# A change to a kernel

A Trainium2 kernel in Tile. Each change is traced through the code before it is run; then its result is given, and at the end why.

## The reference

~~~python
import jax, jax.numpy as jnp
from jax import lax
import numpy as np
D_MODEL = 1024
BATCH = 1
SEQ = 512
DEPTH = 2
N_MIXERS = 2
GLA_HEADS = 4
GLA_KEY_DIM = D_MODEL // 2
GLA_VAL_DIM = D_MODEL
GLA_HEAD_K = GLA_KEY_DIM // GLA_HEADS
GLA_HEAD_V = GLA_VAL_DIM // GLA_HEADS
GLA_GATE_RANK = 16
GLA_GATE_TAU = 16.0
GLA_CHUNK = 64
GLA_IN_DIM = 2 * GLA_KEY_DIM + 2 * GLA_VAL_DIM + GLA_GATE_RANK
SC_WIDTH = D_MODEL
CONV_WIDTH = 3
D_FF = ((8 * D_MODEL // 3 + 255) // 256) * 256
N_GLA = (DEPTH + 1) // 2
N_SC = DEPTH // 2
RMS_EPS = 1e-6
kernel_name = "hybrid_gla_shortconv_convffn"
def rmsnorm(x, g):
    x32 = x.astype(jnp.float32)
    y = x32 * lax.rsqrt(jnp.mean(x32 * x32, axis=-1, keepdims=True) + RMS_EPS)
    return y.astype(x.dtype) * g
def causal_dwconv(x, w):
    T = x.shape[1]
    K = w.shape[1]
    xp = jnp.pad(x, ((0, 0), (K - 1, 0), (0, 0)))
    y = xp[:, 0:T] * w[:, 0]
    for j in range(1, K):
        y = y + xp[:, j:j + T] * w[:, j]
    return y
def to_chunks(t, n_heads, head_dim):
    B, T, _ = t.shape
    n = T // GLA_CHUNK
    return t.reshape(B, n, GLA_CHUNK, n_heads, head_dim).transpose(0, 3, 1, 2, 4)
def gla_mixer(h, w_in, w_gate_up, b_gate, head_norm_g, w_out):
    B, T, _ = h.shape
    proj = h @ w_in
    s1 = GLA_KEY_DIM
    s2 = 2 * GLA_KEY_DIM
    s3 = s2 + GLA_VAL_DIM
    s4 = s3 + GLA_VAL_DIM
    q, k, v, g, a_low = proj[..., :s1], proj[..., s1:s2], proj[..., s2:s3], proj[..., s3:s4], proj[..., s4:]
    log_a = jax.nn.log_sigmoid((a_low @ w_gate_up + b_gate).astype(jnp.float32)) / GLA_GATE_TAU
    qc = to_chunks(q.astype(jnp.float32) * (GLA_HEAD_K ** -0.5), GLA_HEADS, GLA_HEAD_K)
    kc = to_chunks(k.astype(jnp.float32), GLA_HEADS, GLA_HEAD_K)
    vc = to_chunks(v.astype(jnp.float32), GLA_HEADS, GLA_HEAD_V)
    lc = to_chunks(log_a, GLA_HEADS, GLA_HEAD_K)
    bcum = jnp.cumsum(lc, axis=3)
    b_last = bcum[..., -1, :]
    q_in = qc * jnp.exp(bcum)
    k_in = kc * jnp.exp(-bcum)
    mask = jnp.tril(jnp.ones((GLA_CHUNK, GLA_CHUNK), dtype=bool))
    scores = jnp.where(mask, jnp.einsum('bhncd,bhnsd->bhncs', q_in, k_in), 0.0)
    o_intra = jnp.einsum('bhncs,bhnse->bhnce', scores, vc)
    k_dec = kc * jnp.exp(b_last[..., None, :] - bcum)
    chunk_kv = jnp.einsum('bhncd,bhnce->bhnde', k_dec, vc)
    def step(S, inp):
        q_n, kv_n, dec_n = inp
        o_n = jnp.einsum('bhcd,bhde->bhce', q_n, S)
        S = dec_n[..., None] * S + kv_n
        return S, o_n
    S0 = jnp.zeros((B, GLA_HEADS, GLA_HEAD_K, GLA_HEAD_V), jnp.float32)
    xs = (q_in.transpose(2, 0, 1, 3, 4), chunk_kv.transpose(2, 0, 1, 3, 4), jnp.exp(b_last).transpose(2, 0, 1, 3))
    _, o_inter = lax.scan(step, S0, xs)
    o = o_intra + o_inter.transpose(1, 2, 0, 3, 4)
    o = o.transpose(0, 2, 3, 1, 4).reshape(B, T, GLA_HEADS, GLA_HEAD_V)
    o = o * lax.rsqrt(jnp.mean(o * o, axis=-1, keepdims=True) + RMS_EPS)
    o = o.astype(h.dtype) * head_norm_g
    o = o.reshape(B, T, GLA_VAL_DIM) * jax.nn.silu(g)
    return o @ w_out
def short_conv_mixer(h, w_in, conv_w, w_out):
    proj = h @ w_in
    b, c, u = proj[..., :SC_WIDTH], proj[..., SC_WIDTH:2 * SC_WIDTH], proj[..., 2 * SC_WIDTH:]
    y = b * causal_dwconv(c * u, conv_w)
    return y @ w_out
def conv_ffn(h, w_up, conv_w, w_down):
    up = causal_dwconv(h @ w_up, conv_w)
    a, u = up[..., :D_FF], up[..., D_FF:]
    return (jax.nn.silu(a) * u) @ w_down
def setup_inputs(seed: int = 0) -> dict:
    key = jax.random.key(seed)
    ks = jax.random.split(key, 16)
    f32 = jnp.float32
    out_scale = (2.0 * DEPTH) ** -0.5
    nrm = lambda k, shape, s: jax.random.normal(k, shape, f32) * s
    return {
        "x": nrm(ks[0], (BATCH, SEQ, D_MODEL), 1.0),
        "norm_mix_g": 1.0 + nrm(ks[1], (DEPTH, D_MODEL), 0.02),
        "norm_ffn_g": 1.0 + nrm(ks[2], (DEPTH, D_MODEL), 0.02),
        "gla_w_in": nrm(ks[3], (N_GLA, D_MODEL, GLA_IN_DIM), D_MODEL ** -0.5),
        "gla_w_gate_up": nrm(ks[4], (N_GLA, GLA_GATE_RANK, GLA_KEY_DIM), GLA_GATE_RANK ** -0.5),
        "gla_b_gate": nrm(ks[5], (N_GLA, GLA_KEY_DIM), 0.1),
        "gla_head_norm_g": 1.0 + nrm(ks[6], (N_GLA, GLA_HEADS, GLA_HEAD_V), 0.02),
        "gla_w_out": nrm(ks[7], (N_GLA, GLA_VAL_DIM, D_MODEL), GLA_VAL_DIM ** -0.5 * out_scale),
        "sc_w_in": nrm(ks[8], (N_SC, D_MODEL, 3 * SC_WIDTH), D_MODEL ** -0.5),
        "sc_conv_w": nrm(ks[9], (N_SC, SC_WIDTH, CONV_WIDTH), CONV_WIDTH ** -0.5),
        "sc_w_out": nrm(ks[10], (N_SC, SC_WIDTH, D_MODEL), SC_WIDTH ** -0.5 * out_scale),
        "ffn_w_up": nrm(ks[11], (DEPTH, D_MODEL, 2 * D_FF), D_MODEL ** -0.5),
        "ffn_conv_w": nrm(ks[12], (DEPTH, 2 * D_FF, CONV_WIDTH), CONV_WIDTH ** -0.5),
        "ffn_w_down": nrm(ks[13], (DEPTH, D_FF, D_MODEL), D_FF ** -0.5 * out_scale),
        "final_norm_g": 1.0 + nrm(ks[14], (D_MODEL,), 0.02),
    }
def reference(x, norm_mix_g, norm_ffn_g, gla_w_in, gla_w_gate_up, gla_b_gate, gla_head_norm_g, gla_w_out,
              sc_w_in, sc_conv_w, sc_w_out, ffn_w_up, ffn_conv_w, ffn_w_down, final_norm_g):
    for i in range(DEPTH):
        h = rmsnorm(x, norm_mix_g[i])
        j = i // N_MIXERS
        if i % N_MIXERS == 0:
            x = x + gla_mixer(h, gla_w_in[j], gla_w_gate_up[j], gla_b_gate[j], gla_head_norm_g[j], gla_w_out[j])
        else:
            x = x + short_conv_mixer(h, sc_w_in[j], sc_conv_w[j], sc_w_out[j])
        h = rmsnorm(x, norm_ffn_g[i])
        x = x + conv_ffn(h, ffn_w_up[i], ffn_conv_w[i], ffn_w_down[i])
    return rmsnorm(x, final_norm_g)
_drawn_inputs = setup_inputs
def setup_inputs(seed=0):
    import zlib
    import numpy as np
    out = dict(_drawn_inputs(seed))
    spreads = {}
    factors = {'norm_ffn_g': 4.559, 'gla_b_gate': 3.547, 'gla_head_norm_g': 7.6, 'final_norm_g': 2.878}
    for name, (base, spread) in spreads.items():
        noise = np.random.default_rng([zlib.crc32(name.encode()), seed]).standard_normal(out[name].shape)
        drawn = base * np.exp(spread * noise) if base else spread * noise
        out[name] = __import__('jax').numpy.asarray(drawn.astype(out[name].dtype))
    for name, factor in factors.items():
        out[name] = (out[name] * factor).astype(out[name].dtype)
    return out
~~~

## The kernel

This version passes the check below. Lines that stand in the diff are not repeated here, as marked.

~~~python
from contextlib import ExitStack
import numpy as np
import concourse.bass as bass
import concourse.tile as tile
from concourse import mybir
from concourse._compat import with_exitstack
from concourse.masks import make_identity
F32 = mybir.dt.float32
F32R = mybir.dt.float32r
AF = mybir.ActivationFunctionType
ALU = mybir.AluOpType
P = 128
T = 512
D = 1024
KD = D // P
DFF = 2816
NFF = DFF // P
NH = 4
DV = 256
CH = 64
NPAIR = T // P
EPS = 1e-6
UNIT = 1024
DOWN_CUTS = ((0, 8), (8, 16), (16, 22))
@with_exitstack
def trunk_kernel(ctx, tc, xT, w_qk, w_v, w_g, w_al, w_up_gate, b_gate, w_go, w_sc, w_so, w_up, w_dn,
                 vecs, sc_cw, ff_cw, out):
    nc = tc.nc
    V, S, G, PE = nc.vector, nc.scalar, nc.gpsimd, nc.tensor
    const = ctx.enter_context(tc.tile_pool(name="const", bufs=1))
    wraw = ctx.enter_context(tc.tile_pool(name="wraw", bufs=4))
    wsp = ctx.enter_context(tc.tile_pool(name="wsp", bufs=3))
    work = ctx.enter_context(tc.tile_pool(name="work", bufs=2))
    big = ctx.enter_context(tc.tile_pool(name="big", bufs=1))
# ... lines 35 to 110 stand in the diff
        for i, (a, b) in enumerate(terms):
            a, b = (b, a) if w_moving else (a, b)
            PE.matmul(out, lhsT=a, rhs=b, start=first and i == 0, stop=last and i == 2)
    def group(name, xs, nunits=1):
# ... lines 115 to 394 stand in the diff
    a = {k: np.asarray(v) for k, v in inputs.items()}
    lay = np.ascontiguousarray
    def cols(w):
        k, n = w.shape[0] // P, w.shape[1] // P
        return lay(w.reshape(k, P, n, P).transpose(2, 1, 0, 3).reshape(n, P, k * P))
    def per_channel(g):
# ... lines 401 to 407 stand in the diff
        a["norm_mix_g"][0], a["norm_ffn_g"][0], a["norm_mix_g"][1], a["norm_ffn_g"][1],
        a["final_norm_g"], a["gla_head_norm_g"][0].reshape(-1))], axis=1)
    ins = {
        "xT": lay(a["x"][0].T).reshape(KD, P, T),
        "w_qk": cols(wi[:, :1024]),
        "w_v": lay(wv),
        "w_g": cols(wi[:, 2048:3072]),
        "w_al": lay(wi[:, 3072:].reshape(KD, P, 16).transpose(1, 0, 2)),
        "w_up_gate": lay(a["gla_w_gate_up"][0]),
        "b_gate": lay(a["gla_b_gate"]),
        "w_go": cols(a["gla_w_out"][0]),
        "w_sc": lay(sc),
        "w_so": cols(a["sc_w_out"][0]),
        "w_up": lay(up),
        "w_dn": np.stack([cols(w) for w in a["ffn_w_down"]]),
        "vecs": lay(vecs),
        "sc_cw": lay(a["sc_conv_w"][0].reshape(KD, P, 3).transpose(1, 0, 2)),
        "ff_cw": lay(a["ffn_conv_w"].reshape(2, 2 * NFF, P, 3).transpose(2, 0, 1, 3)),
    }
    nc = _bacc.Bacc("TRN2", target_bir_lowering=False, num_devices=1)
    arrays, args = {}, []
    for name, arr in ins.items():
        arrays[f"in_{name}"] = arr
        args.append(nc.dram_tensor(f"in_{name}", arr.shape, mybir.dt.from_np(arr.dtype), kind="ExternalInput").ap())
    args.append(nc.dram_tensor("out_0", (KD, P, T), F32, kind="ExternalOutput").ap())
    with tile.TileContext(nc) as tc:
        trunk_kernel(tc, *args)
    r = _run(nc, [arrays], core_ids=[0])
    o = r.results[0]["out_0"]
    return lay(o.reshape(D, T).T).reshape(1, T, D)
~~~

## The check

Each version is built for the chip and then run in the instruction-level simulator with its race detector on. The run must end, and the outputs must be finite and agree with the reference within bounds. A version can fail by a data race, a semaphore race, a deadlock, NaN or inf, wrong values, a read of memory that it has not written, or a refusal by the build. The simulator fills memory that was never written with NaN and refuses most reads of bytes that still belong to an earlier tile. Tile gives a tile its slot at its first write; tiles of one tag take their slots in the order in which the code first writes them, while other ready work may be reordered; a deadlock over slots is found when the kernel is built.

## Change 1, to the kernel above

~~~diff
--- before.py
+++ after.py
@@ -35,76 +35,115 @@
     psp = ctx.enter_context(tc.tile_pool(name="psp", bufs=8, space=bass.MemoryType.PSUM))
     def ps(name):
         return psp.tile([P, T], F32, tag="ps", name=name)
-    def wk(name, shape=(P, T), dt=F32, bufs=2):
-        return work.tile(list(shape), dt, tag=name, name=name, bufs=bufs)
+    def wk(name, shape=(P, T), dt=F32, bufs=2, tag=None):
+        return work.tile(list(shape), dt, tag=tag or name, name=name, bufs=bufs)
     def bt(tag, name, shape=(P, T), dt=F32):
         return big.tile(list(shape), dt, tag=tag, name=name)
-    x = []
-    for k in range(KD):
-        xk = const.tile([P, T], F32, name=f"x{k}")
-        nc.sync.dma_start(xk, xT[k])
-        x.append(xk)
-    vec = const.tile([P, 6 * KD], F32, name="vec")
-    nc.scalar.dma_start(vec, vecs)
-    col = lambda i, k: vec[:, i * KD + k:i * KD + k + 1]
-    alw = const.tile([P, KD, 16], F32, name="alw")
-    nc.scalar.dma_start(alw, w_al)
-    wup = bt("b20h", "wup", (33, T))
-    G.memset(wup, 0.0)
-    nc.scalar.dma_start(wup[0:16, :], w_up_gate)
-    nc.scalar.dma_start(wup[32:33, :], b_gate)
-    sccw = const.tile([P, KD, 3], F32, name="sccw")
-    nc.scalar.dma_start(sccw, sc_cw)
-    ffcw = const.tile([P, 2, 2 * NFF, 3], F32, name="ffcw")
-    nc.scalar.dma_start(ffcw, ff_cw)
-    ident = const.tile([P, P], F32, name="ident")
-    make_identity(nc, ident)
+    epst = const.tile([P, 1], F32, name="epst")
+    G.memset(epst, EPS)
     ones = const.tile([P, P], F32, name="ones")
     G.memset(ones, 1.0)
-    causal = const.tile([P, P], F32, name="causal")
-    G.affine_select(out=causal, in_=ones, compare_op=ALU.is_ge, fill=0.0, base=0,
-                    pattern=[[1, P]], channel_multiplier=-1)
-    tri = const.tile([P, P], F32, name="tri")
-    G.memset(tri, 1.0 / 16.0)
-    G.affine_select(out=tri, in_=tri, compare_op=ALU.is_ge, fill=0.0, base=0,
-                    pattern=[[1, P]], channel_multiplier=-1)
-    G.memset(tri[0:CH, CH:P], 0.0)
-    epst = const.tile([P, 1], F32, name="epst")
-    G.memset(epst, EPS)
+    warm = bt("b21h", "warm", (P, T), F32R)
+    G.memset(warm.bitcast(F32), 0.0)
+    sink = ps("warm")
+    for _ in range(8):
+        PE.matmul(sink, lhsT=warm[:, 0:P], rhs=warm, start=True, stop=True)
+    warm_act = const.tile([P, 1], F32, name="warm_act")
+    S.activation(warm_act, epst, AF.Sqrt)
     class Weights:
-        def __init__(self, units):
-            self.units, self.raw, self.split, self.nl, self.ns = units, {}, {}, 0, 0
+        def __init__(self):
+            self.units, self.raw, self.split, self.hold = [], {}, {}, {}
+            self.nl = self.ns = self.ng = 0
         def load(self):
             if self.nl < len(self.units):
                 src = self.units[self.nl]
                 r = wraw.tile([P, UNIT], F32, tag="wraw", name=f"wr{self.nl}")
                 n = src.shape[1]
-                nc.sync.dma_start(r[:, :n], src)
+                step = UNIT // 2 if self.nl < 2 else UNIT
+                for c in range(0, n, step):
+                    nc.sync.dma_start(r[:, c:min(c + step, n)], src[:, c:min(c + step, n)])
                 self.raw[self.nl] = r[:, :n]
                 self.nl += 1
         def part(self):
             if self.ns < len(self.units):
+                tiles = self.hold.pop(self.ns, lambda: None)()
                 r = self.raw.pop(self.ns)
                 n = r.shape[1]
-                h = wsp.tile([P, UNIT], F32R, tag="wh", name=f"wh{self.ns}")
-                l = wsp.tile([P, UNIT], F32R, tag="wl", name=f"wl{self.ns}")
-                S.copy(h[:, :n], r)
-                V.tensor_sub(l[:, :n], r, h[:, :n].bitcast(F32))
-                self.split[self.ns] = (h[:, :n], l[:, :n])
+                whole = 8 <= self.ns < 16
+                step = UNIT // 2 if self.ns < 2 or tiles else UNIT
+                if not tiles:
+                    h = wsp.tile([P, UNIT], F32R, tag="wh", name=f"wh{self.ns}")
+                    l = wsp.tile([P, UNIT], F32R, tag="wl", name=f"wl{self.ns}")
+                blocks = []
+                for i, c in enumerate(range(0, n, step)):
+                    e = min(c + step, n)
+                    hh, ll = tiles[i] if tiles else (h[:, c:e], l[:, c:e])
+                    hh, ll = hh[:, :e - c], ll[:, :e - c]
+                    S.copy(hh, r[:, c:e])
+                    V.tensor_sub(ll, r[:, c:e], hh.bitcast(F32))
+                    blocks += [(hh[:, b:b + P], ll[:, b:b + P]) for b in range(0, e - c, P)]
+                self.split[self.ns] = (h, l) if whole else blocks
                 self.ns += 1
-        def get(self, i):
+        def take(self):
             self.load()
             self.part()
-            return self.split.pop(i)
-    units = [w_qk[i] for i in range(8)] + [w_v[i] for i in range(8)] + [w_g[i] for i in range(8)]
-    units += [w_go[i] for i in range(8)]
+            self.ng += 1
+            return self.split.pop(self.ng - 1)
+    W = Weights()
+    W.units += [w_qk[i] for i in range(8)] + [w_v[i] for i in range(8)] + [w_g[i] for i in range(8)]
+    W.units += [w_go[i] for i in range(8)]
     def ff_units(l):
         u = [w_up[l, j] for j in range(2 * NFF)]
         return u + [w_dn[l, m][:, a * P:b * P] for m in range(KD) for a, b in DOWN_CUTS]
-    units += ff_units(0) + [w_sc[i] for i in range(3 * KD)] + [w_so[i] for i in range(KD)] + ff_units(1)
-    W = Weights(units)
-    nextu = iter(range(len(units)))
-    take = lambda: W.get(next(nextu))
+    W.units += ff_units(0) + [w_sc[i] for i in range(3 * KD)] + [w_so[i] for i in range(KD)] + ff_units(1)
+    take = W.take
+    vec = const.tile([P, 6 * KD], F32, name="vec")
+    nc.scalar.dma_start(vec, vecs)
+    col = lambda i, k: vec[:, i * KD + k:i * KD + k + 1]
+    x = [const.tile([P, T], F32, name=f"x{k}") for k in range(KD)]
+    alw = const.tile([P, KD, 16], F32, name="alw")
+    nc.sync.dma_start(x[0], xT[0])
+    W.load()
+    nc.sync.dma_start(x[1], xT[1])
+    W.load()
+    nc.sync.dma_start(x[2], xT[2])
+    nc.scalar.dma_start(alw, w_al)
+    for k in range(3, KD):
+        nc.sync.dma_start(x[k], xT[k])
+    W.load()
+    W.load()
+    zraw = bt("b6l", "zraw")
+    G.memset(zraw, 0.0)
+    for g in range(4):
+        nc.scalar.dma_start(zraw[32 * g + 1:32 * g + 17, :], w_up_gate)
+    for g in range(2):
+        nc.scalar.dma_start(zraw[32 * g:32 * g + 1, :], b_gate)
+    sccw = const.tile([P, KD, 3], F32, name="sccw")
+    nc.scalar.dma_start(sccw, sc_cw)
+    ffcw = const.tile([P, 2, 2 * NFF, 3], F32, name="ffcw")
+    nc.scalar.dma_start(ffcw, ff_cw)
+    als = [bt(f"b5{hl}", f"als{hl}", (P, 4, P), F32R) for hl in "hl"]
+    for t in als:
+        G.memset(t.bitcast(F32), 0.0)
+    ident = const.tile([P, P], F32, name="ident")
+    make_identity(nc, ident)
+    onesr = const.tile([P, P], F32R, name="onesr")
+    V.tensor_copy(onesr, ones)
+    causal = const.tile([P, P], F32, name="causal")
+    G.affine_select(out=causal, in_=ones, compare_op=ALU.is_ge, fill=0.0, base=0,
+                    pattern=[[1, P]], channel_multiplier=-1)
+    mid = const.tile([P, P + 1], F32, name="mid")
+    G.memset(mid, 0.0)
+    G.memset(mid[0:CH, 0:CH], -1.0 / 16.0)
+    G.affine_select(out=mid[0:CH, 0:CH], in_=mid[0:CH, 0:CH], compare_op=ALU.is_gt, fill=0.0, base=0,
+                    pattern=[[-1, CH]], channel_multiplier=1)
+    G.memset(mid[CH:P, CH:P], 1.0 / 16.0)
+    G.affine_select(out=mid[CH:P, CH:P], in_=mid[CH:P, CH:P], compare_op=ALU.is_ge, fill=0.0, base=0,
+                    pattern=[[1, CH]], channel_multiplier=-1)
+    G.memset(mid[0:CH, P:P + 1], 1.0 / 16.0)
+    sms = [bt(f"b20{i}", f"sm{i}", (P, NPAIR, P)) for i in "hl"]
+    for t in sms:
+        G.memset(t, 0.0)
     def mm3(out, wparts, xparts, first, last, w_moving=False):
         (wh, wl), (xh, xl) = wparts, xparts
         terms = ((wh, xh), (wh, xl), (wl, xh)) if not w_moving else ((wh, xh), (wl, xh), (wh, xl))
@@ -115,280 +154,376 @@
         out = ps(name)
         k = 0
         for _ in range(nunits):
-            h, l = take()
-            for b in range(h.shape[1] // P):
-                c = slice(b * P, (b + 1) * P)
-                mm3(out, (h[:, c], l[:, c]), xs[k], k == 0, k == len(xs) - 1)
+            for w in take():
+                mm3(out, w, xs[k], k == 0, k == len(xs) - 1)
                 k += 1
         assert k == len(xs)
         return out
-    def split_to(src, hname, lname, pool_tag):
-        h = big.tile([P, T], F32R, tag=f"{pool_tag}h", name=hname)
-        l = big.tile([P, T], F32R, tag=f"{pool_tag}l", name=lname)
+    def split_to(src, name, tag):
+        h = bt(f"{tag}h", f"{name}h", (P, T), F32R)
+        l = bt(f"{tag}l", f"{name}l", (P, T), F32R)
         S.copy(h, src)
         V.tensor_sub(l, src, h.bitcast(F32))
         return h, l
     xparts = [None] * KD
     acc = [None]
-    def norm_in(k, gi):
+    def norm_parts(k, gi):
+        h = bt(f"x{k}h", f"xh{k}", (P, T), F32R)
+        l = bt(f"x{k}l", f"xl{k}", (P, T), F32R)
+        S.activation(h, x[k], AF.Copy, scale=col(gi, k))
+        V.scalar_tensor_tensor(l, x[k], col(gi, k), h.bitcast(F32), op0=ALU.mult, op1=ALU.subtract)
+        xparts[k] = (h, l)
+    def norm_squares(k):
         if k == 0:
             acc[0] = wk("acc", bufs=1)
-        if gi is not None:
-            h = big.tile([P, T], F32R, tag=f"x{k}h", name=f"xh{k}")
-            l = big.tile([P, T], F32R, tag=f"x{k}l", name=f"xl{k}")
-            S.activation(h, x[k], AF.Copy, scale=col(gi, k))
-            V.scalar_tensor_tensor(l, x[k], col(gi, k), h.bitcast(F32), op0=ALU.mult, op1=ALU.subtract)
-            xparts[k] = (h, l)
-        if k == 0:
             S.activation(acc[0], x[k], AF.Square)
         else:
             sq = wk("sq")
             S.activation(sq, x[k], AF.Square)
             V.tensor_add(acc[0], acc[0], sq)
-    def bcast_rows(rt, n):
-        dg = wk("sq", (P, n, P))
-        V.tensor_tensor(dg, ident.unsqueeze(1).to_broadcast([P, n, P]),
-                        rt.unsqueeze(2).to_broadcast([P, n, P]), ALU.mult)
+    def inv_rms(ss, n, cnt, name):
+        rt = wk(name, (P, n))
+        S.activation(rt, ss, AF.Sqrt, bias=epst, scale=1.0 / cnt)
+        V.reciprocal(rt, rt)
+        return rt
+    def token_sums(sq, n=NPAIR):
+        pt = ps("sums")
+        for t in range(n):
+            PE.matmul(pt[:, t:t + 1], lhsT=sq[:, t * P:(t + 1) * P], rhs=ones[:, 0:1], start=True, stop=True)
+        return pt[:, 0:n]
+    def diag_parts(rt):
+        rh = wk("rh", (P, NPAIR), F32R)
+        V.tensor_copy(rh, rt)
+        rl = wk("rl", (P, NPAIR))
+        V.tensor_sub(rl, rt, rh.bitcast(F32))
+        dg = []
+        for part in (rh.bitcast(F32), rl):
+            d = wk("dg", (P, NPAIR, P), F32R, tag="sq")
+            V.tensor_tensor(d, ident.unsqueeze(1).to_broadcast([P, NPAIR, P]),
+                            part.unsqueeze(2).to_broadcast([P, NPAIR, P]), ALU.mult)
+            dg.append(d)
+        return dg
+    def bcast_rows(dg):
         o = ps("rbc")
-        PE.matmul(o, lhsT=ones, rhs=dg.rearrange("p a b -> p (a b)"), start=True, stop=True)
+        for i, d in enumerate(dg):
+            PE.matmul(o, lhsT=onesr, rhs=d.rearrange("p a b -> p (a b)"), start=i == 0, stop=i == 1)
         return o
-    def inv_rms(ss, n, cnt, name):
-        sd = wk(name + "sd", (P, n))
-        S.activation(sd, ss, AF.Sqrt, bias=epst, scale=1.0 / cnt)
-        rt = wk(name + "rt", (P, n))
-        V.reciprocal(rt, sd)
-        return rt
-    def norm_scale():
-        pt = ps("ssq")
-        for t in range(NPAIR):
-            PE.matmul(pt[:, t:t + 1], lhsT=acc[0][:, t * P:(t + 1) * P], rhs=ones[:, 0:1],
-                      start=True, stop=True)
-        rt = inv_rms(pt[:, 0:NPAIR], NPAIR, D, "n")
-        o = bcast_rows(rt, NPAIR)
+    def norm_stats():
+        rt = inv_rms(token_sums(acc[0]), NPAIR, D, "rt")
+        return rt, diag_parts(rt)
+    def norm_rows(dg):
         r = wk("r", bufs=1)
-        S.copy(r, o)
-        return r, rt
+        S.copy(r, bcast_rows(dg))
+        return r
     def conv3(u, cw, name):
         c = wk(name)
         S.activation(c, u, AF.Copy, scale=cw[:, 2:3])
         V.scalar_tensor_tensor(c[:, 1:], u[:, :T - 1], cw[:, 1:2], c[:, 1:], op0=ALU.mult, op1=ALU.add)
         V.scalar_tensor_tensor(c[:, 2:], u[:, :T - 2], cw[:, 0:1], c[:, 2:], op0=ALU.mult, op1=ALU.add)
         return c
-    for _ in range(4):
-        W.load()
-    alh = wsp.tile([P, KD, P], F32R, tag="wh", name="alh")
-    all_ = wsp.tile([P, KD, P], F32R, tag="wl", name="all_")
-    G.memset(alh.bitcast(F32), 0.0)
-    G.memset(all_.bitcast(F32), 0.0)
-    S.copy(alh[:, :, 0:16], alw)
-    V.tensor_sub(all_[:, :, 0:16], alw, alh[:, :, 0:16].bitcast(F32))
-    for k in range(KD):
-        norm_in(k, 0)
-        if k in (2, 4):
-            W.part()
+    norm_parts(0, 0)
+    W.part()
+    norm_parts(1, 0)
+    W.part()
+    for i, t in enumerate(als):
+        ks = slice(4 * i, 4 * i + 4)
+        S.copy(t[:, :, 1:17], alw[:, ks])
+        V.tensor_sub(t[:, :, 97:113], alw[:, ks], t[:, :, 1:17].bitcast(F32))
+        for c in (33, 65):
+            V.tensor_copy(t[:, :, c:c + 16], t[:, :, 1:17].bitcast(F32))
+    for k in range(2, KD):
+        norm_parts(k, 0)
+    wq = [take(), take()]
+    q_ps = [ps("q0"), ps("q1")]
     al_ps = ps("al")
     for k in range(KD):
-        mm3(al_ps, (alh[:, k], all_[:, k]), xparts[k], k == 0, k == KD - 1)
-    q_ps = [group(f"q{h}", xparts) for h in range(2)]
-    r, rt = norm_scale()
-    al = bt("b20l", "al", (33, T))
-    G.memset(al, 1.0)
-    V.tensor_mul(al[0:32, :], al_ps[0:32, :], r[0:32, :])
+        for h in range(2):
+            mm3(q_ps[h], wq[h][k], xparts[k], k == 0, k == KD - 1)
+        for i in range(2):
+            PE.matmul(al_ps, lhsT=als[k // 4][:, k % 4], rhs=xparts[k][i], start=k == 0 and i == 0,
+                      stop=k == KD - 1 and i == 1)
+    for k in range(KD):
+        norm_squares(k)
+    q_ps.append(group("q2", xparts))
+    rt, dg = norm_stats()
+    q_ps.append(group("q3", xparts))
+    r = norm_rows(dg)
+    qs, ks = [], []
+    def key_head(h):
+        kp = group(f"k{h}", xparts)
+        kt = bt(f"b{18 + h // 2}{'hl'[h % 2]}", f"ks{h}")
+        V.tensor_mul(kt, kp, r)
+        ks.append(kt)
+    al = bt("b6h", "al")
+    V.tensor_mul(al, al_ps, r)
+    alr = bt("b21h", "alr", (P, T), F32R)
+    S.copy(alr, al)
+    V.tensor_sub(alr[64:96], al[64:96], alr[64:96].bitcast(F32))
+    for g in range(2):
+        G.memset(alr[32 * g:32 * g + 1].bitcast(F32), 1.0)
+    zw = bt("b21l", "zw", (P, T), F32R)
+    S.copy(zw, zraw)
+    V.tensor_sub(zw[32:64], zraw[32:64], zw[32:64].bitcast(F32))
+    for h in range(NH):
+        qt = bt(f"b{16 + h // 2}{'hl'[h % 2]}", f"qs{h}")
+        V.scalar_tensor_tensor(qt, q_ps[h], float(P) ** -0.5, r, op0=ALU.mult, op1=ALU.mult)
+        qs.append(qt)
+    key_head(0)
     lsig = []
     for t in range(NPAIR):
         z = ps("z")
-        PE.matmul(z, lhsT=al[:, t * P:(t + 1) * P], rhs=wup, start=True, stop=True)
-        za = wk("u", bufs=3)
+        PE.matmul(z, lhsT=alr[:, t * P:(t + 1) * P], rhs=zw, start=True, stop=True)
         ls = bt(f"b{t // 2}{'hl'[t % 2]}", f"lsig{t}")
         V.tensor_single_scalar(ls, z, 0.0, op=ALU.min)
+        za = wk("u", bufs=3)
         V.scalar_tensor_tensor(za, ls, 2.0, z, op0=ALU.mult, op1=ALU.subtract)
         S.activation(za, za, AF.Exp)
         S.activation(za, za, AF.Ln, bias=1.0)
         V.tensor_sub(ls, ls, za)
         lsig.append(ls)
-    q_ps += [group(f"q{h}", xparts) for h in range(2, NH)]
-    qs, ks = [], []
-    for h in range(NH):
-        qt = bt(f"b{2 + h // 2}{'hl'[h % 2]}", f"qs{h}")
-        V.scalar_tensor_tensor(qt, q_ps[h], float(P) ** -0.5, r, op0=ALU.mult, op1=ALU.mult)
-        qs.append(qt)
-    for h in range(NH):
-        kp = group(f"k{h}", xparts)
-        kt = bt(f"b{4 + h // 2}{'hl'[h % 2]}", f"ks{h}")
-        V.tensor_mul(kt, kp, r)
-        ks.append(kt)
+    for h in range(1, NH):
+        key_head(h)
+    wst = [None] * NH
+    def decays(h):
+        w = wk("wst", (P, NPAIR, 2), bufs=4)
+        wst[h] = wk("wsum", (P, NPAIR), bufs=4)
+        for i in range(2):
+            bc = ps("bc")
+            for b in range(2):
+                PE.matmul(bc[:, b * (P + 1):(b + 1) * (P + 1)], lhsT=lsig[2 * i + b][:, h * P:(h + 1) * P],
+                          rhs=mid, start=True, stop=True)
+            b3 = bc[:, 0:2 * (P + 1)].rearrange("p (a b) -> p a b", b=P + 1)
+            V.tensor_copy(w[:, 2 * i:2 * i + 2, :], b3[:, :, P - 1:P + 1])
+            for src, sign in ((qs[h], 1.0), (ks[h], -1.0)):
+                e = wk("e", (P, 2, P), tag="c0" if sign > 0 else "c1")
+                S.activation(e, b3[:, :, 0:P], AF.Exp, scale=sign)
+                s = src[:, 2 * i * P:2 * (i + 1) * P]
+                V.tensor_mul(s, s, e.rearrange("p a b -> p (a b)"))
+        V.tensor_add(wst[h][:, 0:3], w[:, 0:3, 0], w[:, 1:4, 1])
+        S.activation(wst[h][:, 0:3], wst[h][:, 0:3], AF.Exp)
     v = [[bt(f"b{8 + t}{n}", f"v{t}{n}") for n in "hl"] for t in range(NPAIR)]
-    for n in range(2):
-        vps = [ps(f"v{n}_{t}") for t in range(NPAIR)]
-        for u in range(4):
-            h, l = take()
-            for b in range(2):
-                k = 2 * u + b
-                c = slice(b * T, (b + 1) * T)
-                for t in range(NPAIR):
-                    ts = slice(t * P, (t + 1) * P)
-                    xh, xl = xparts[k]
-                    mm3(vps[t], (h[:, c], l[:, c]), (xh[:, ts], xl[:, ts]), k == 0, k == KD - 1, w_moving=True)
-        for t in range(NPAIR):
-            S.activation(v[t][n], vps[t], AF.Copy, scale=rt[:, t:t + 1])
-    yo = []
+    vps = [None] * NPAIR
+    def v_unit(n, u):
+        if u == 0:
+            vps[:] = [ps(f"v{n}_{t}") for t in range(NPAIR)]
+        wh, wl = take()
+        for b in range(2):
+            k = 2 * u + b
+            c = slice(b * T, (b + 1) * T)
+            for t in range(NPAIR):
+                xh, xl = xparts[k]
+                ts = slice(t * P, (t + 1) * P)
+                mm3(vps[t], (wh[:, c], wl[:, c]), (xh[:, ts], xl[:, ts]), k == 0, k == KD - 1, w_moving=True)
+        if u == 3:
+            for t in range(NPAIR):
+                S.activation(v[t][n], vps[t], AF.Copy, scale=rt[:, t:t + 1])
+    kdt, st, sm = [None] * NH, [None] * NH, [None] * NH
+    yo, hss = [None] * 2 * NH, [None] * NH
+    def head_scores(h):
+        sp = ps("sc")
+        kt_ps = ps("kt")
+        for p in range(NPAIR):
+            c = slice(p * P, (p + 1) * P)
+            PE.matmul(sp[:, c], lhsT=ks[h][:, c], rhs=qs[h][:, c], start=True, stop=True)
+        for p in range(NPAIR - 1):
+            c = slice(p * P, (p + 1) * P)
+            PE.transpose(kt_ps[:, c], ks[h][:, c], ident)
+        sm[h] = sms[h % 2]
+        V.copy_predicated(sm[h], causal.bitcast(mybir.dt.uint32).unsqueeze(1).to_broadcast([P, NPAIR, P]),
+                          sp.rearrange("p (a b) -> p a b", b=P))
+        kdt[h] = bt(f"b2{'hl'[h % 2]}", f"kdt{h}", (P, 3 * P))
+        S.copy(kdt[h], kt_ps[:, :3 * P])
+    def head_states(h):
+        hl = "hl"[h % 2]
+        a, b = bt(f"b3{hl}", f"sta{h}", (P, 2, DV)), bt(f"b4{hl}", f"stb{h}", (P, DV))
+        st[h] = [a[:, 0], a[:, 1], b]
+        kva, kvb = ps("kva"), ps("kvb")
+        for p, kv in enumerate((kva[:, 0:DV], kva[:, DV:2 * DV], kvb[:, 0:DV])):
+            PE.matmul(kv, lhsT=kdt[h][:, p * P:(p + 1) * P],
+                      rhs=v[p][h // 2][:, (h % 2) * DV:(h % 2 + 1) * DV], start=True, stop=True)
+            if p:
+                V.tensor_add(st[h][p], st[h][p - 1], kv)
+            S.activation(st[h][p], st[h][p] if p else kv, AF.Copy, scale=wst[h][:, p:p + 1])
+    sqs = [None] * NH
+    def head_out(h):
+        sqs[h] = bt(f"b7{'hl'[h % 2]}", f"sqs{h}")
+        for e in range(2):
+            op = ps("o")
+            for p in range(NPAIR):
+                c = slice(p * P, (p + 1) * P)
+                ve = v[p][h // 2][:, (h % 2) * DV + e * P:(h % 2) * DV + (e + 1) * P]
+                PE.matmul(op[:, c], lhsT=ve, rhs=sm[h][:, p], start=True, stop=p == 0)
+                if p:
+                    PE.matmul(op[:, c], lhsT=st[h][p - 1][:, e * P:(e + 1) * P], rhs=qs[h][:, c],
+                              start=False, stop=True)
+            i = 2 * h + e
+            yo[i] = bt(f"b{12 + h}{'hl'[e]}", f"o{i}")
+            S.activation(yo[i], op, AF.Copy, scale=col(5, i))
+            if e == 0:
+                S.activation(sqs[h], op, AF.Square)
+            else:
+                sq = wk("sq")
+                S.activation(sq, op, AF.Square)
+                V.tensor_add(sqs[h], sqs[h], sq)
+    ssm = const.tile([P, NH, NPAIR], F32, name="ssm")
+    def head_sums(h):
+        V.tensor_copy(ssm[:, h, :], token_sums(sqs[h]))
     def gate_tile(i):
         gp = group(f"g{i}", xparts)
         gt = wk("u", bufs=3)
         V.tensor_mul(gt, gp, r)
         S.activation(gt, gt, AF.Silu)
         V.tensor_mul(yo[i], yo[i], gt)
-    sms = [bt(f"b6{i}", f"sm{i}", (P, NPAIR, P)) for i in "hl"]
-    for t in sms:
-        G.memset(t, 0.0)
-    ssm = const.tile([P, NH, NPAIR], F32, name="ssm")
-    for h in range(NH):
-        hl = "hl"[h % 2]
-        bc = ps("bc")
-        for t in range(NPAIR):
-            PE.matmul(bc[:, t * P:(t + 1) * P], lhsT=lsig[t][:, h * P:(h + 1) * P], rhs=tri,
-                      start=True, stop=True)
-        bc3 = bc.rearrange("p (c s) -> p c s", s=CH)
-        bl = wk("bl", (P, 2 * NPAIR))
-        V.tensor_copy(bl, bc3[:, :, CH - 1])
-        ebl = wk("ebl", (P, NPAIR, 2))
-        S.activation(ebl.rearrange("p a b -> p (a b)"), bl, AF.Exp)
-        dec = wk("dec", (P, NPAIR))
-        V.tensor_mul(dec, ebl[:, :, 0], ebl[:, :, 1])
-        eq = wk("c0")
-        S.activation(eq, bc, AF.Exp)
-        ek = wk("c0")
-        S.activation(ek, bc, AF.Exp, scale=-1.0)
-        db = wk("c1", (P, 2 * NPAIR, CH))
-        V.tensor_tensor(db, bc3, bl.unsqueeze(2).to_broadcast([P, 2 * NPAIR, CH]), ALU.subtract)
-        S.activation(db, db, AF.Exp, scale=-1.0)
-        qi = wk("c1", (P, NPAIR, 2, CH))
-        V.tensor_mul(qi.rearrange("p a b s -> p (a b s)"), qs[h], eq)
-        qp = bt(f"b12{hl}", f"qp{h}", (P, NPAIR, 2, CH))
-        G.tensor_copy(qp[:, :, 0, :], qi[:, :, 0, :])
-        V.tensor_tensor(qp[:, :, 1, :], qi[:, :, 1, :],
-                        ebl[:, :, 0:1].to_broadcast([P, NPAIR, CH]), ALU.mult)
-        kk = wk("kk", (P, 2 * NPAIR, 2, CH), bufs=1)
-        k3 = ks[h].rearrange("p (c s) -> p c s", s=CH)
-        V.tensor_mul(kk[:, :, 0, :], k3, ek.rearrange("p (c s) -> p c s", s=CH))
-        V.tensor_mul(kk[:, :, 1, :], k3, db)
-        kk5 = kk.rearrange("p (a b) i s -> p a b i s", b=2)
-        kd = bt(f"b13{hl}", f"kd{h}", (P, NPAIR, 2, CH))
-        V.tensor_tensor(kd[:, :, 0, :], kk5[:, :, 0, 1, :],
-                        ebl[:, :, 1:2].to_broadcast([P, NPAIR, CH]), ALU.mult)
-        G.tensor_copy(kd[:, :, 1, :], kk5[:, :, 1, 1, :])
-        kkf = kk.rearrange("p c i s -> p (c i s)")
-        sp = ps("sc")
-        for p in range(NPAIR):
-            for b in range(2):
-                PE.matmul(sp[:, (2 * p + b) * CH:(2 * p + b + 1) * CH],
-                          lhsT=kkf[:, p * 2 * P + b * CH:p * 2 * P + b * CH + P], rhs=qi[:, p, b, :],
-                          start=True, stop=True)
-        sm = sms[h % 2]
-        V.copy_predicated(sm, causal.bitcast(mybir.dt.uint32).unsqueeze(1).to_broadcast([P, NPAIR, P]),
-                          sp.rearrange("p (a b) -> p a b", b=P))
-        kt_ps = ps("kt")
-        for p in range(NPAIR - 1):
-            PE.transpose(kt_ps[:, p * P:(p + 1) * P], kd[:, p].rearrange("p b s -> p (b s)"), ident)
-        kdt = bt(f"b14{hl}", f"kdt{h}", (P, 3 * P))
-        S.copy(kdt, kt_ps[:, :3 * P])
-        st = [bt(f"b15{hl}", f"sta{h}", (P, 2, DV)), bt(f"b21{hl}", f"stb{h}", (P, DV))]
-        st = [st[0][:, 0], st[0][:, 1], st[1]]
-        for p in range(NPAIR - 1):
-            kv = ps("kv")
-            PE.matmul(kv[:, :DV], lhsT=kdt[:, p * P:(p + 1) * P], rhs=v[p][h // 2][:, (h % 2) * DV:(h % 2 + 1) * DV],
-                      start=True, stop=True)
-            if p == 0:
-                V.tensor_copy(st[0], kv[:, :DV])
-            else:
-                V.scalar_tensor_tensor(st[p], st[p - 1], dec[:, p:p + 1], kv[:, :DV], op0=ALU.mult, op1=ALU.add)
-        sqs = bt(f"b7{hl}", f"sqs{h}")
-        for e in range(2):
-            op = ps("o")
-            for p in range(NPAIR):
-                c = slice(p * P, (p + 1) * P)
-                ve = v[p][h // 2][:, (h % 2) * DV + e * P:(h % 2) * DV + (e + 1) * P]
-                PE.matmul(op[:, c], lhsT=ve, rhs=sm[:, p], start=True, stop=p == 0)
-                if p:
-                    PE.matmul(op[:, c], lhsT=st[p - 1][:, e * P:(e + 1) * P],
-                              rhs=qp[:, p].rearrange("p b s -> p (b s)"), start=False, stop=True)
-            ot = bt(f"b{16 + h}{'hl'[e]}", f"o{2 * h + e}")
-            S.activation(ot, op, AF.Copy, scale=col(5, 2 * h + e))
-            yo.append(ot)
-            if e == 0:
-                S.activation(sqs, op, AF.Square)
-            else:
-                sq = wk("sq")
-                S.activation(sq, op, AF.Square)
-                V.tensor_add(sqs, sqs, sq)
-        hp = ps("hss")
-        for t in range(NPAIR):
-            PE.matmul(hp[:, t:t + 1], lhsT=sqs[:, t * P:(t + 1) * P], rhs=ones[:, 0:1],
-                      start=True, stop=True)
-        V.tensor_copy(ssm[:, h, :], hp[:, 0:NPAIR])
-        gate_tile(2 * h)
-        gate_tile(2 * h + 1)
-    hr = inv_rms(ssm.rearrange("p a b -> p (a b)"), NH * NPAIR, DV, "h")
-    yparts = []
-    for h in range(NH):
-        rp = bcast_rows(hr[:, h * NPAIR:(h + 1) * NPAIR], NPAIR)
-        for e in range(2):
-            i = 2 * h + e
+    yparts = [None] * KD
+    def head_norm(hs):
+        n = len(hs) * NPAIR
+        hr = inv_rms(ssm[:, hs[0]:hs[-1] + 1, :].rearrange("p a b -> p (a b)"), n, DV, f"hr{hs[0]}")
+        return {h: diag_parts(hr[:, i * NPAIR:(i + 1) * NPAIR]) for i, h in enumerate(hs)}
+    def head_y(h, dg):
+        rp = bcast_rows(dg)
+        for i in (2 * h, 2 * h + 1):
             t = wk("u", bufs=3)
             V.tensor_mul(t, yo[i], rp)
-            yparts.append(split_to(t, f"yh{i}", f"yl{i}", f"b{i}"))
+            yparts[i] = split_to(t, f"y{i}", f"b{i}")
+    decays(0)
+    decays(1)
+    for u in range(4):
+        v_unit(0, u)
+    head_scores(0)
+    v_unit(1, 0)
+    head_states(0)
+    decays(2)
+    v_unit(1, 1)
+    head_out(0)
+    head_scores(1)
+    decays(3)
+    v_unit(1, 2)
+    head_sums(0)
+    head_states(1)
+    v_unit(1, 3)
+    head_out(1)
+    head_scores(2)
+    gate_tile(0)
+    head_sums(1)
+    head_states(2)
+    gate_tile(1)
+    head_out(2)
+    head_scores(3)
+    gate_tile(2)
+    head_sums(2)
+    head_states(3)
+    gate_tile(3)
+    head_out(3)
+    dgs = head_norm((0,))
+    gate_tile(4)
+    head_sums(3)
+    head_y(0, dgs[0])
+    dgs = head_norm((1,))
+    gate_tile(5)
+    head_y(1, dgs[1])
+    dgs = head_norm((2,))
+    gate_tile(6)
+    head_y(2, dgs[2])
+    dgs = head_norm((3,))
+    gate_tile(7)
+    head_y(3, dgs[3])
     def residual(src, gi):
         for m in range(KD):
-            op = src(m)
-            V.tensor_add(x[m], x[m], op)
-            norm_in(m, gi)
+            V.tensor_add(x[m], x[m], src(m))
+            norm_parts(m, gi)
+            norm_squares(m)
     residual(lambda m: group(f"go{m}", yparts), 1)
-    def ffn(l, gnext):
-        gp, sc = [], {}
-        def post(j, ups):
+    def ffn_up(l):
+        gp, r = [], None
+        for j in range(NFF):
+            ups = [group("up0", xparts)]
+            if j == 0:
+                _, dg = norm_stats()
+            ups.append(group("up1", xparts))
+            if j == 0:
+                r = norm_rows(dg)
             cs = []
             for i in range(2):
                 u = wk("u", bufs=3)
-                V.tensor_mul(u, ups[i], sc["r"])
+                V.tensor_mul(u, ups[i], r)
                 cs.append(conv3(u, ffcw[:, l, i * NFF + j, :], f"c{i}"))
             S.activation(cs[0], cs[0], AF.Silu)
             V.tensor_mul(cs[1], cs[1], cs[0])
-            gp.append(split_to(cs[1], f"gh{j}", f"gl{j}", f"b{j}"))
-        pend = []
-        for j in range(NFF):
-            ups = []
-            for i in range(2):
-                ups.append(group(f"up{i}", xparts))
-                if j == 0 and i == 0:
-                    sc["r"], _ = norm_scale()
-            post(j, ups)
-        residual(lambda m: group(f"dn{m}", gp, nunits=3), gnext)
-    ffn(0, 2)
+            gp.append(split_to(cs[1], f"g{j}", f"b{j}"))
+        return gp
+    gp = ffn_up(0)
+    residual(lambda m: group(f"dn{m}", gp, nunits=3), 2)
     yparts = []
-    rr = None
     for i in range(KD):
-        bp = group("scb", xparts)
+        cp = group("scc", xparts)
         if i == 0:
-            rr, _ = norm_scale()
-        cp = group("scc", xparts)
+            _, dg = norm_stats()
         up = group("scu", xparts)
+        if i == 0:
+            r = norm_rows(dg)
         cr = wk("u", bufs=3)
-        V.tensor_mul(cr, cp, rr)
+        V.tensor_mul(cr, cp, r)
         ur = wk("u", bufs=3)
-        V.tensor_mul(ur, up, rr)
+        V.tensor_mul(ur, up, r)
         V.tensor_mul(ur, ur, cr)
         cv = conv3(ur, sccw[:, i, :], "c0")
-        br = wk("c1")
-        V.tensor_mul(br, bp, rr)
-        V.tensor_mul(cv, cv, br)
-        yparts.append(split_to(cv, f"sh{i}", f"sl{i}", f"b{i}"))
+        V.tensor_mul(cv, cv, r)
+        bp = group("scb", xparts)
+        V.tensor_mul(cv, cv, bp)
+        yparts.append(split_to(cv, f"s{i}", f"b{i}"))
     residual(lambda m: group(f"so{m}", yparts), 3)
-    ffn(1, None)
-    rf, _ = norm_scale()
-    for k in range(KD):
-        o = wk("u", bufs=3)
-        V.scalar_tensor_tensor(o, x[k], col(4, k), rf, op0=ALU.mult, op1=ALU.mult)
-        nc.sync.dma_start(out[k], o)
+    gp = ffn_up(1)
+    for i in range(3):
+        W.hold[len(W.units) - 3 + i] = lambda i=i: [
+            [bt(f"x{2 * i + j}{hl}", f"wlast{i}{j}{hl}", (P, T), F32R) for hl in "hl"] for j in range(2)]
+    for m in range(KD - 1):
+        V.tensor_add(x[m], x[m], group(f"dn{m}", gp, nunits=3))
+        norm_squares(m)
+    wlast = take() + take() + take()
+    HT = T // 2
+    def last_group(op, th, ks):
+        c = slice(th * HT, (th + 1) * HT)
+        for k in ks:
+            gh, gl = gp[k]
+            mm3(op, wlast[k], (gh[:, c], gl[:, c]), k == 0, k == NFF - 1)
+    def last_square(op, th):
+        c = slice(th * HT, (th + 1) * HT)
+        V.tensor_add(x[KD - 1][:, c], x[KD - 1][:, c], op)
+        sq = wk("sq", (P, HT))
+        S.activation(sq, x[KD - 1][:, c], AF.Square)
+        return sq
+    def last_stats(sq, th):
+        pt = ps("sums")
+        for t in range(2):
+            c = slice(th * HT + t * P, th * HT + (t + 1) * P)
+            PE.matmul(pt[:, t:t + 1], lhsT=acc[0][:, c], rhs=ones[:, 0:1], start=True, stop=False)
+            PE.matmul(pt[:, t:t + 1], lhsT=sq[:, t * P:(t + 1) * P], rhs=ones[:, 0:1], start=False, stop=True)
+        return inv_rms(pt[:, 0:2], 2, D, f"rl{th}")
+    def last_rows(rt):
+        rb = ps("rb")
+        for t in range(2):
+            PE.matmul(rb[:, t * P:(t + 1) * P], lhsT=rt[:, t:t + 1].to_broadcast([P, P]), rhs=ident,
+                      start=True, stop=True)
+        return rb[:, 0:HT]
+    def last_out(rb, th):
+        c = slice(th * HT, (th + 1) * HT)
+        for q in range(2):
+            o = wraw.tile([P, 4, HT], F32, tag="wraw", name=f"o{th}{q}")
+            for i in range(4):
+                k = 4 * q + i
+                V.scalar_tensor_tensor(o[:, i], x[k][:, c], col(4, k), rb, op0=ALU.mult, op1=ALU.mult)
+            nc.sync.dma_start(out[4 * q:4 * q + 4, :, c].rearrange("a p t -> p a t"), o)
+    ops = [ps("dn7a")[:, 0:HT], ps("dn7b")[:, 0:HT]]
+    last_group(ops[0], 0, range(NFF))
+    sq = last_square(ops[0], 0)
+    last_group(ops[1], 1, range(0, 7))
+    rl = last_stats(sq, 0)
+    last_group(ops[1], 1, range(7, 14))
+    rb = last_rows(rl)
+    last_group(ops[1], 1, range(14, NFF))
+    last_out(rb, 0)
+    sq = last_square(ops[1], 1)
+    last_out(last_rows(last_stats(sq, 1)), 1)
 def kernel(**inputs):
     import concourse.bacc as _bacc
     from concourse.bass_utils import run_bass_kernel_spmd as _run
@@ -401,7 +536,7 @@
         return g.reshape(-1, P).T
     wi = a["gla_w_in"][0]
     wv = wi[:, 1024:2048].reshape(4, 2, P, 2, T).transpose(3, 0, 2, 1, 4).reshape(8, P, 1024)
-    sc = cols(a["sc_w_in"][0]).reshape(3, KD, P, UNIT).transpose(1, 0, 2, 3).reshape(3 * KD, P, UNIT)
+    sc = cols(a["sc_w_in"][0]).reshape(3, KD, P, UNIT)[[1, 2, 0]].transpose(1, 0, 2, 3).reshape(3 * KD, P, UNIT)
     up = np.stack([cols(w).reshape(2, NFF, P, UNIT).transpose(1, 0, 2, 3).reshape(2 * NFF, P, UNIT)
                    for w in a["ffn_w_up"]])
     vecs = np.concatenate([per_channel(g) for g in (
~~~

### Trace

1. Hunks in order.
   - `wk` gains `tag=`. Set-up moves: `warm` (tag b21h), `sink`, `zraw` (b6l), `als` (b5h/b5l), `onesr`, `mid` [128,129] in place of `tri`, `sms` on b20h/b20l.
   - `Weights`: split loads, `hold`, block lists, whole tiles for units 8 to 15, `take` with `ng`.
   - Norm helpers: `norm_parts`, `norm_squares`, `token_sums`, `diag_parts` (tag sq, F32R), `bcast_rows` with `onesr`.
   - Gate: four 32-row groups `alr`/`zw`. GLA: `decays`, `v_unit`, `head_*`, interleaved; new b tags.
   - FFN and short conv: group order c, u, b, and `sc` rows permuted `[1, 2, 0]`.
   - Tail: last three down units in x0..x5 tags, two 256-token halves, outputs through `wraw`.

2. Weight pipeline. Before the first take there are four loads and two `W.part()` calls. `wq = [take(), take()]` runs parts 2 and 3, so `wh3` is the fourth tile of a three-slot tag while `wh0` is unread. Can that deadlock? `wh0` is freed by the q0 matmuls, which need `xparts[0..7]` and unit 0. All of those are written before the second take, since `for k in range(2, KD): norm_parts(k, 0)` precedes it. Nothing q0 needs stands behind `wh3`. `wr4` and `wr5` reuse slots read by parts 0 and 1. No cycle.

3. Unit shapes. Units 8 to 15 return `(h, l)` of 1024 columns, and `v_unit` slices `b * T`. Others return eight blocks, or six for a 768-wide down unit. With `tiles` set, `h` is unbound but `whole` is false, and the conditional expression does not evaluate it. The order q, k, v, g, go matches the takes: eight for q and k, eight `v_unit`, eight `gate_tile`.

4. PSUM at the start: q0, q1, al, q2, sums, q3, rbc make seven of eight slots before any q is evacuated; `sink` ends with its eight matmuls. `key_head(0)` follows the q evacuations. During `v_unit(1, *)` four `vps` stay open and the transient sc/kt, kva/kvb, o, bc and sums share the other four, each freed by V or S work needing no later `vps`. It fits.

5. Gate values. `als` columns 1, 33 and 65 hold the high weights and 97 the low ones, so `al_ps` rows carry A_hi three times and A_lo once, for xh plus xl. `alr[64:96]` becomes the rounding residue; `zw[32:64]` becomes the low part of `zraw`. The product is hi·whi + hi·wlo + residue·whi + A_lo·whi. Rows 0 and 32 of `alr` are set to 1.0 after `S.copy(alr, al)` and meet b high and b low. Rows 64 and 96 are zero on both sides. `zraw` is fully memset before its DMAs, so no byte is unwritten. F32R operands filled by a bitcast memset also occurred in the previous version (`alh`), which went into F32R matmuls.

6. `mid`. For columns t<64, rows s>t hold -1/16: bc = cum(t) - cum(63). For t≥64, rows 64..t hold 1/16. Column 128 sums the first half: B1; column 127 is B2. Hence q·exp(bc) times k·exp(-bc) gives the decay between query and key. The select on `mid[CH:P, CH:P]` uses base 0: is the channel counted from the slice's first partition? The Trainium skill does not say. Read as a view of 64 rows it gives the lower chunk correctly; an absolute count would zero the block. This stays a residual risk.

7. State recurrence. `wst` = exp(B2_p + B1_{p+1}) from `w[:,0:3,0] + w[:,1:4,1]`. `st[p] = (st[p-1] + kv_p) * wst_p` moves the reference from the middle of pair p to that of p+1, which is the scale q' expects. At p=0 only kv is scaled. Pair 3 needs no state, and three kv products are made. The algebra agrees with the chunked reference. Exponents cover at most 64 steps divided by 16, so overflow is not in sight.

8. Order of heads. `decays(2)` and `decays(3)` precede `head_scores(2)` and `(3)`. `head_states(2)` follows `v_unit(1,3)`. `sms[0]` is rewritten for head 2 after `head_out(0)`; its upper part stays zero because the same causal mask is used, and Tile orders the accesses. kdt, sta, stb and sqs alternate by parity, each reused after its last reader in the code. `yparts` take b0..b7 after `head_out(3)` and `head_sums(3)`, so lsig, kdt, st and sqs are dead by then.

9. Tag sq has two slots, and `diag_parts` holds both until `bcast_rows`. Does anything between write sq? At q3, up1, scu and `gate_tile(4)` with `head_sums(3)`: none does. `head_norm((1,))` comes after `head_y(0)`. Closed. `r` with one slot is rewritten only after its last reader. `rt` has two slots and is read through `v_unit(1,3)` before the next norm.

10. PSUM groups. `token_sums` writes single columns, each started and stopped, with no group open. `kva` holds two complete groups in one bank; the Trainium skill says clearing affects bits, not data, so the first kv survives the second start. PE writes against S and V reads of that bank are serialized by Tile. `last_stats` opens one column, accumulates and closes it before the next starts. `ops[0]` and `ops[1]` are separate banks.

11. Short conv. Permuted rows give c, u, b per channel tile, as taken. `cv` is multiplied by r and then by `bp` from PSUM, equal to b·conv(c·u).

12. Tail. `hold` keys are set with 24 units left, while parts run only two ahead, so no held unit has been split. The x0..x5 tags were last read by the up groups. The 768 unit gives tiles of 512 and 256 columns, read only where written; 8+8+6 = 22 blocks equal `NFF`. acc covers x0..x6 and `sq` adds x7. `last_rows` uses a zero-step stationary operand against `ident` and yields rt[n] in every row. `o` is 4·256·4 = 4096 bytes, the wraw slot size. The STT has one PSUM input, which is legal.

13. Space: `kk` (4 KiB) and several small tags leave; `onesr`, `mid` and small tags add about 1.9 KiB. Big tags number the same.

14. No fault found. The riskiest new access is the select on `mid[CH:P, CH:P]`, supported by reading partitions relative to the slice; the likeliest slot fault, `wh3`, is closed by `norm_parts` preceding the takes. The forecast is a pass.

Verdict before the run: it passes the check (chance of passing: 84 in 100).

### Result

The version passed the check.

## Why change 1 passed

A near version gave wrong values:

~~~text
output 0 (1, 512, 1024): relative error 9.281e-02 (under 2e-2 is asked for); farthest at (0, 397, 897): -1.8886003494262695 for -0.46675077080726624
~~~

From that version to this one:

~~~diff
--- before.py
+++ after.py
@@ -537,5 +537,5 @@
     wi = a["gla_w_in"][0]
     wv = wi[:, 1024:2048].reshape(4, 2, P, 2, T).transpose(3, 0, 2, 1, 4).reshape(8, P, 1024)
-    sc = cols(a["sc_w_in"][0]).reshape(3, KD, P, UNIT).transpose(1, 0, 2, 3).reshape(3 * KD, P, UNIT)
+    sc = cols(a["sc_w_in"][0]).reshape(3, KD, P, UNIT)[[1, 2, 0]].transpose(1, 0, 2, 3).reshape(3 * KD, P, UNIT)
     up = np.stack([cols(w).reshape(2, NFF, P, UNIT).transpose(1, 0, 2, 3).reshape(2 * NFF, P, UNIT)
                    for w in a["ffn_w_up"]])
~~~

The easiest break is the short-conv block's weight order. The old loop took three groups per channel tile as b, c, u; the new loop takes `cp = group("scc", xparts)`, then `up`, then, after the convolution, `bp = group("scb", xparts)`. `group` takes no unit name: `take` hands out units strictly in sequence, so the variable names carry no check. The host packing must therefore emit c, u, b, and `cols(a["sc_w_in"][0]).reshape(3, KD, P, UNIT)[[1, 2, 0]]` does so. The reference splits the projection as b, c, u, so indices 1, 2, 0 are c, u, b.

The near version differs only in lacking `[[1, 2, 0]]`. There `cp` held b, `up` held c and `bp` held u, giving u·conv(b·c) in place of b·conv(c·u). Shapes, units and synchronization are identical, so it built and ran. Only the comparison caught it: relative error 9.281e-02 against 2e-2, with -1.8886003494262695 for -0.46675077080726624. The rule that decides the case comes from the code: the order of `take` calls must equal the packed order.

The trace in hindsight. The forecast was right. Step 11 decided it: the permuted rows match the order of takes.

Step 7 is false in "Exponents cover at most 64 steps divided by 16": `wst` adds B2 of one pair and B1 of the next, 128 steps. For that sum the exponent is not positive, so it cannot overflow.

Step 8 is false in "its upper part stays zero": `causal` keeps column at least partition, so the zero part of `sm` lies below the diagonal.

Step 6 left open how `affine_select` counts channels on `mid[CH:P, CH:P]`. The pass makes the slice-relative count likely in the simulator, since an absolute count would zero that block; the chip was not run.

To carry over. When a kernel consumes weights by position and a loop's group order changes, check that the host packing is permuted to the same order; a mismatch of equal shapes shows only as wrong values.
